# A change to a kernel

A Trainium2 kernel in raw Bass. Each change is traced through the code before it is run; then its result is given, and at the end why.

## The inputs

From the reference program:

~~~python
D_MODEL = 1024
BATCH = 1
SEQ = 1024
DEPTH = 1
N_MIXERS = 4
RMS_EPS = 1e-6
Q_BLOCK = 128
SSD_D_INNER = 2 * D_MODEL
SSD_HEAD_DIM = 64
SSD_HEADS = SSD_D_INNER // SSD_HEAD_DIM
SSD_GROUPS = 8
SSD_HEADS_PER_GROUP = SSD_HEADS // SSD_GROUPS
SSD_STATE = 128
SSD_CONV = 4
SSD_CHUNK = 128
SSD_CONV_DIM = SSD_D_INNER + 2 * SSD_GROUPS * SSD_STATE
SSD_IN_DIM = SSD_D_INNER + SSD_CONV_DIM + SSD_HEADS
SB_HEAD_DIM = 64
SB_HEADS = D_MODEL // SB_HEAD_DIM
LRU_WIDTH = 1408
LRU_BLOCKS = 16
LRU_BLOCK_DIM = LRU_WIDTH // LRU_BLOCKS
LRU_CONV = 4
LRU_C = 8.0
DIFF_HEAD_DIM = 64
DIFF_HEADS = D_MODEL // (2 * DIFF_HEAD_DIM)
ROPE_THETA = 10000.0
MOE_GROUPS = 4
MOE_EXPERTS_PER_GROUP = 8
MOE_EXPERTS = MOE_GROUPS * MOE_EXPERTS_PER_GROUP
MOE_TOP_K = 2
MOE_FF = 512
MOE_ROW_BLOCK = 128
kernel_name = 'hybrid_ssd_stickbreak_rglru_diffattn_hmoe'
~~~

The reference program's inputs, by name, type and shape:

~~~text
x: float32 [1, 1024, 1024]
positions: int32 [1, 1024]
norm_mix: float32 [1, 1024]
norm_ffn: float32 [1, 1024]
ssd_w_in: float32 [1, 1024, 6176]
ssd_conv_w: float32 [1, 4, 4096]
ssd_conv_b: float32 [1, 4096]
ssd_dt_bias: float32 [1, 32]
ssd_a_log: float32 [1, 32]
ssd_d: float32 [1, 32]
ssd_norm: float32 [1, 2048]
ssd_w_out: float32 [1, 2048, 1024]
sb_w_in: float32 [0, 1024, 3072]
sb_w_out: float32 [0, 1024, 1024]
lru_w_in: float32 [0, 1024, 2816]
lru_conv_w: float32 [0, 4, 1408]
lru_conv_b: float32 [0, 1408]
lru_w_rg: float32 [0, 16, 88, 88]
lru_b_rg: float32 [0, 16, 88]
lru_w_ig: float32 [0, 16, 88, 88]
lru_b_ig: float32 [0, 16, 88]
lru_lambda: float32 [0, 1408]
lru_w_out: float32 [0, 1408, 1024]
diff_w_in: float32 [0, 1024, 3072]
diff_q_norm: float32 [0, 64]
diff_k_norm: float32 [0, 64]
diff_lam_q1: float32 [0, 64]
diff_lam_k1: float32 [0, 64]
diff_lam_q2: float32 [0, 64]
diff_lam_k2: float32 [0, 64]
diff_sub_norm: float32 [0, 128]
diff_w_out: float32 [0, 1024, 1024]
moe_w_group: float32 [1, 1024, 4]
moe_b_group: float32 [1, 4]
moe_w_expert: float32 [1, 1024, 32]
moe_b_expert: float32 [1, 32]
moe_w_gate: float32 [1, 32, 1024, 512]
moe_w_up: float32 [1, 32, 1024, 512]
moe_w_down: float32 [1, 32, 512, 1024]
~~~

## The kernel

This version passes the check below. Parts that the changes do not touch are left out, as marked.

~~~python
from contextlib import ExitStack
import concourse.bass as bass
from concourse import mybir
ALU = mybir.AluOpType
ACT = mybir.ActivationFunctionType
AX = mybir.AxisListType
F32 = mybir.dt.float32
F32R = mybir.dt.float32r
I32 = mybir.dt.int32
U32 = mybir.dt.uint32
P = 128
EPS = 1e-6
HEAD_DIM = 64
GROUPS = 8
R = 4
STATE = 128
TAPS = 4
GCH = R * HEAD_DIM
TILES = 6
HALF = 512
UNITS = [(0, 0), (0, 1), (1, 0), (1, 1), (2, 0), (2, 1), (3, 0), (3, 1), (4, 0), (5, 0), (4, 1), (5, 1)]
NU = len(UNITS)
PLAN = {1: [11, NU + 0], 2: [NU + 1], 3: [NU + 2, NU + 3], 4: [NU + 4], 5: [NU + 5, NU + 6],
        6: [NU + 7], 7: [NU + 8, NU + 9], 8: [NU + 10]}
CYCLE = 16
FIRST_PIECES = 2 * TILES
EARLY = {1: [("wo", 2), ("wo", 3), ("wo", 4), ("wo", 5)], 4: [(3, 10), (3, 11)], 6: [(4, 12), (4, 13)],
         7: [(5, 14), (5, 15)]}
LATE = {1: [(1, 6), (1, 7)], 2: [(2, 8), (2, 9)], 8: [(0, 16), (0, 17)]}
TILE_PLACE = [0, 6, 8, 10, 12, 14]
EG = 4
EPG = 8
NE = EG * EPG
MAXB = 52
# ... lines 35 to 41 stand in the diff
    NT = T // P
    NH = GROUPS * R
    DIN = GROUPS * GCH
    XBC = DIN
    DTC = XBC + DIN + 2 * GROUPS * STATE
    CT = (DIN + 2 * GROUPS * STATE) // P
    LASTG = GROUPS - 1
    with ExitStack() as ctx:
        def sb(name, shape, dt=F32):
            return ctx.enter_context(nc.sbuf_tensor(name, shape, dt))
        def sem(name):
            return ctx.enter_context(nc.semaphore(name))
        uTh = sb("uTh", [P, KD, T], F32R)
        uTl = sb("uTl", [P, KD, T], F32R)
        wh = sb("wh", [P, 2, KD, P], F32R)
        wl = sb("wl", [P, 2, KD, P], F32R)
        raw = sb("raw", [P, 2, 512])
        woh = sb("woh", [P, 2, D], F32R)
        wol = sb("wol", [P, 2, D], F32R)
        xr = sb("xr", [P, 2, 3 + HALF])
        v = sb("v", [P, HALF])
        xbc = sb("xbc", [P, 2, 4, T])
        zs = sb("zs", [P, 2, T])
        E = sb("E", [P, 2, R, P])
        xdt = sb("xdt", [P, 2, GCH])
        xds = sb("xds", [P, 2, GCH])
        btok = sb("btok", [P, 2, P])
        cbm = sb("cbm", [P, P])
        S = sb("S", [P, 2, GCH])
        ysb = sb("ysb", [P, GCH])
        ygf = sb("ygf", [P, 2, P])
        sq = sb("sq", [P, 2, P])
        yh = sb("yh", [P, 2, P], F32R)
        yl = sb("yl", [P, 2, P], F32R)
        ms = sb("ms", [P, 2])
        rstd = sb("rstd", [P, 2])
        dtT = sb("dtT", [P, GROUPS, NT, R])
        acum = sb("acum", [P, GROUPS, NT, R])
        eac = sb("eac", [P, GROUPS, NT, R])
        dst = sb("dst", [P, GROUPS, NT, R])
        dch = sb("dch", [P, GROUPS, NT, R])
        ident = sb("ident", [P, P])
        tri = sb("tri", [P, P])
        ones = sb("ones", [P, P])
        cw = sb("cw", [P, TAPS + 1, CT])
        dsk = sb("dsk", [P, 2 * GROUPS])
        nw = sb("nw", [P, 2 * GROUPS])
        alogb = sb("alogb", [P, NH])
        dtb = sb("dtb", [P, NH])
        ssq = sb("ssq", [P, NT])
        msx = sb("msx", [P, NT])
# ... lines 93 to 102 left out
        proj_ps = [ctx.enter_context(nc.psum_tensor(f"proj{j}", [P, 512], F32)) for j in range(2)]
        tcb_ps = [ctx.enter_context(nc.psum_tensor(f"tcb{j}", [P, 4, P], F32)) for j in range(2)]
        y_ps = ctx.enter_context(nc.psum_tensor("y_ps", [P, 2, GCH], F32))
        st_ps = ctx.enter_context(nc.psum_tensor("st_ps", [P, 2, GCH], F32))
        out_ps = [ctx.enter_context(nc.psum_tensor(f"out{j}", [P, 512], F32)) for j in range(2)]
# ... lines 108 to 135 left out
        proj_done = sem("proj_done")
# ... lines 137 to 180 left out
        def wait(eng, s, G, per, add):
            if G[0] is None and G[1] * per + add <= 0:
                return
            eng.wait_ge(s, val(G, per, add))
        def pick(ap, G):
            return ap[:, bass.ds(gidx(G), 1)] if G[0] is not None else ap[:, G[1]:G[1] + 1]
        def unit_of(G, i):
            return (nxt(G), i - NU) if i >= NU else (G, i)
        def first(G):
            return G[0] is None and G[1] == 0
        def is_last(G):
            return G[0] is None and G[1] == LASTG
        def steps(G):
            last = is_last(G)
            nolater = G[0] is None and G[1] >= LASTG - 1
            plan = {c: [i for i in PLAN[c] if not (last and i >= NU)] for c in PLAN}
# ... lines 197 to 201 left out
        def groups(eng, body):
# ... lines 203 to 205 left out
            body((None, LASTG - 1))
            body((None, LASTG))
        def unit_b(plan, c):
            return plan[c][1] if len(plan[c]) > 1 else None
        def piece_wait(eng, s, G, place, extra):
            wait(eng, s, G, CYCLE, FIRST_PIECES + place + extra)
        block = ctx.enter_context(nc.Block())
# ... lines 213 to 217 left out
        def _(sp):
            xt = x.rearrange("(i p) d -> p i d", p=P)
            for i in range(NT):
                sp.dma_start(hacc[:, i, :], xt[:, i, :]).then_inc(x_loaded[i], 16)
                if i == 0:
                    sp.dma_start(wb, norm_w.partition_broadcast(P)).then_inc(consts_loaded, 16)
                    sp.dma_start(dtb[:], dt_bias.partition_broadcast(P)).then_inc(consts_loaded, 16)
                    sp.dma_start(alogb[:], a_log.partition_broadcast(P)).then_inc(consts_loaded, 16)
                    sp.dma_start(dall, d_skip.partition_broadcast(P)).then_inc(consts_loaded, 16)
                    sp.dma_start(rows[:, 0, :], conv_w.rearrange("k (n p) -> (k n) p", p=P)).then_inc(consts_loaded, 16)
                    sp.dma_start(rows[0:CT, 1, :], conv_b.rearrange("(n p) -> n p", p=P)).then_inc(consts_loaded, 16)
                    sp.dma_start(rows[CT:CT + 2 * GROUPS, 1, :], y_norm.rearrange("(n p) -> n p", p=P)
                                 ).then_inc(consts_loaded, 16)
                    sp.dma_start(wdt.rearrange("p (k n) -> p k n", k=KD),
                                 w_in[:, DTC + NH - P:DTC + NH].rearrange("(k p) n -> p k n", p=P)).then_inc(wdt_loaded, 16)
            def column(G, t):
                if t < 2:
                    return val(G, GCH, XBC + t * P)
                if t < 4:
                    return val(G, STATE, XBC + DIN + (t - 2) * GROUPS * STATE)
                return val(G, GCH, (t - 4) * P)
            def load_tile_piece(G, t, half, slot):
                src = w_in[half * 4 * P:(half + 1) * 4 * P, bass.ds(column(G, t), P)].rearrange("(k p) n -> p k n", p=P)
                sp.dma_start(raw[:, slot, :].rearrange("p (k n) -> p k n", k=4), src).then_inc(raw_loaded[slot], 16)
            def load_piece(G, what, place):
                piece_wait(sp, w_ready, G, place, -1)
                if what == "wo":
                    j = place - (0 if is_last(G) else 2)
                    row = val(G, GCH, (j // 2) * P)
                    sp.dma_start(raw[:, place % 2, :], w_out[bass.ds(row, P), (j % 2) * 512:(j % 2) * 512 + 512]
                                 ).then_inc(raw_loaded[place % 2], 16)
                else:
                    load_tile_piece(nxt(G, 2) if place >= CYCLE else nxt(G), what, place % 2, place % 2)
            def load_e(G, c):
                wait(sp, y_mm, G, NT, c - 1)
                src = acum_dram[bass.ds(val(G, NT * R, c * R), R), :].rearrange("r l -> (r l)").partition_broadcast(P)
                sp.dma_start(E[:, c % 2].rearrange("p r l -> p (r l)"), src).then_inc(e_loaded[c % 2], 16)
            for p in range(FIRST_PIECES):
                if p >= 2:
                    sp.wait_ge(w_ready, p - 1)
                load_tile_piece((None, 0), p // 2, p % 2, p % 2)
            G0 = (None, 0)
            for j in range(2):
                sp.wait_ge(acT_sb, j + 1)
                sp.dma_start(acum_dram[j * P:(j + 1) * P, :], acs[:, j, :]).then_inc(acT_stored, 16)
            sp.wait_ge(acT_stored, 32)
            load_e(G0, 0)
            load_e(G0, 1)
            for half in range(2):
                sp.wait_ge(w_ready, FIRST_PIECES + half - 1)
                load_tile_piece((None, 1), 0, half, half)
            def body(G):
                plan, early, late = steps(G)
                last = is_last(G)
                for c in range(1, 9):
                    if c < NT - 1 or not last:
                        load_e(G, c + 1)
                    for what, place in early[c] + late[c]:
                        load_piece(G, what, place)
                    if last and c == 1:
                        wait(sp, gate_steps, G, 24, 1)
                        wait(sp, conv_steps, G, 32, 32)
# ... lines 280 to 286 stand in the diff
                    sp.dma_start(u2_dram[k * P:(k + 1) * P, :], u2[:, k % 2, :]).then_inc(u2_stored[k % 2], 16)
            groups(sp, body)
            for c in MORE:
                store_u2(router_tile(True, c, 3))
            for j in range(2):
                sp.wait_ge(u2_stored[j], 16 * NT // 2)
        @block.gpsimd
        def _(pool):
            nc.gpsimd.memset(ident[:], 0.0).then_inc(const_steps, 1)
            nc.gpsimd.memset(tri[:], 1.0).then_inc(const_steps, 1)
            nc.gpsimd.memset(ones[:], 1.0).then_inc(const_steps, 1)
            nc.gpsimd.memset(mhalf[:], -0.5).then_inc(const_steps, 1)
            nc.gpsimd.memset(S[:], 0.0).then_inc(const_steps, 1)
            nc.gpsimd.memset(xr[:], 0.0).then_inc(const_steps, 1)
            pool.wait_ge(const_steps, 6)
            nc.gpsimd.affine_select(out=ident[:], in_=ident[:], compare_op=ALU.not_equal, fill=1.0, base=0,
                                    pattern=[[-1, P]], channel_multiplier=1).then_inc(const_steps, 1)
            nc.gpsimd.affine_select(out=tri[:], in_=tri[:], compare_op=ALU.is_ge, fill=0.0, base=0,
                                    pattern=[[1, P]], channel_multiplier=-1).then_inc(const_steps, 1)
            def low(dst, src, hi):
                return nc.gpsimd.tensor_tensor(dst, src, hi.bitcast(F32), ALU.subtract)
            def tile_low(t, half, slot):
                s = (t % 2, slice(half * 4, half * 4 + 4))
                low(wl[:, s[0], s[1], :], raw[:, slot, :].rearrange("p (k n) -> p k n", k=4),
                    wh[:, s[0], s[1], :]).then_inc(w_ready, 1)
            for i in range(NT):
                pool.wait_ge(msx_done, i + 1)
                nc.gpsimd.tensor_tensor(rsx[:, i:i + 1], msx[:, i:i + 1], mhalf[:, i:i + 1], ALU.pow
                                        ).then_inc(rsx_done, 1)
            for p in range(FIRST_PIECES):
                pool.wait_ge(w_hi, p + 1)
                tile_low(p // 2, p % 2, p % 2)
            def piece(G, what, place):
                piece_wait(pool, w_hi, G, place, 1)
                if what == "wo":
                    j = place - (0 if is_last(G) else 2)
                    low(wol[:, j // 2, (j % 2) * 512:(j % 2) * 512 + 512], raw[:, place % 2, :],
                        woh[:, j // 2, (j % 2) * 512:(j % 2) * 512 + 512]).then_inc(w_ready, 1)
                else:
                    tile_low(what, place % 2, place % 2)
            for place in (0, 1):
                piece((None, 0), 0, place)
            def body(G):
                plan, early, late = steps(G)
                last = is_last(G)
                for c in range(1, 9):
                    for what, place in early[c]:
                        piece(G, what, place)
                    k = c - 1
                    wait(pool, ms_done, G, NT, k + 1)
                    nc.gpsimd.tensor_tensor(rstd[:, k % 2:k % 2 + 1], ms[:, k % 2:k % 2 + 1], mhalf[:, 0:1], ALU.pow
                                            ).then_inc(rstd_done, 1)
                    for what, place in late[c]:
                        piece(G, what, place)
# ... lines 341 to 348 left out
        def _(act):
# ... lines 350 to 353 left out
            def free_slot(G, t):
                wait(act, proj_done, G, NU, (-1, 0, 2, 4, 6, 8)[t])
            act.wait_ge(const_steps, 8)
            def square_x(i):
# ... lines 358 to 360 left out
                nc.scalar.activation(junk, hacc[:, i, :], ACT.Square, accum_out=ssq[:, i:i + 1]).then_inc(sumsq_done, 1)
# ... lines 362 to 377 left out
            def copy_unit(G, i):
# ... lines 379 to 385 left out
                wait(act, proj_done, G, NU, i + 1)
                nc.scalar.activation(xr[:, half, 3:3 + HALF], proj_ps[i % 2][:], ACT.Copy).then_inc(raw_copied, 1)
            def tanh_unit(G, i, par):
# ... lines 389 to 393 left out
                else:
                    wait(act, proj_done, G, NU, i + 1)
# ... lines 396 to 407 left out
            def gated(G, k):
                wait(act, gate_steps, G, 24, 3 * k + 3)
                nc.scalar.activation(sq[:], ygf[:], ACT.Square).then_inc(sq_done, 1)
                for t in range(2):
                    nc.scalar.activation(yh[:, t, :], ygf[:, t, :], ACT.Copy, scale=nw[:, bass.ds(val(G, 2, t), 1)]
                                         ).then_inc(yhi_done, 1)
            def piece(G, what, place):
                n = FIRST_PIECES + place
                wait(act, raw_loaded[place % 2], G, 16 * CYCLE // 2, 16 * (n // 2 + 1))
                if what == "wo":
                    j = place - (0 if is_last(G) else 2)
                    nc.scalar.activation(woh[:, j // 2, (j % 2) * 512:(j % 2) * 512 + 512], raw[:, place % 2, :],
                                         ACT.Copy).then_inc(w_hi, 1)
                else:
                    H = nxt(G, 2) if place >= CYCLE else nxt(G)
                    free_slot(H, what)
                    tile_high(what, place % 2)
# ... lines 425 to 437 left out
            def row_sums():
# ... lines 439 to 443 left out
                nc.scalar.activation(dst[:].rearrange(flat), tmp[1], ACT.Exp).then_inc(cum_act, 1)
            G0 = (None, 0)
            for i in range(10):
# ... lines 447 to 465 left out
                if half == 0 and t < 4:
                    act.wait_ge(proj_done, 2 * t + 2)
# ... lines 468 to 476 left out
            for place in (0, 1):
                act.wait_ge(raw_loaded[place], 16 * (FIRST_PIECES // 2 + 1))
                act.wait_ge(proj_done, 11)
                tile_high(0, place)
# ... lines 481 to 512 left out
            def square_h(k):
                if k is None:
                    return
                wait(act, h_steps, (None, LASTG), 2 * NT, 2 * k + 2)
                if k == 0:
                    wait(act, w_ready, (None, LASTG), CYCLE, FIRST_PIECES + 4)
                else:
                    act.wait_ge(sumsq2_done, k)
                nc.scalar.activation(junk2, hacc[:, k, :], ACT.Square, accum_out=ssq[:, k:k + 1]).then_inc(sumsq2_done, 1)
# ... lines 522 to 535 left out
        def _(dve):
            vec = nc.vector
            dve.wait_ge(consts_loaded, 16 * 7)
            def mean_square_x(i):
                dve.wait_ge(sumsq_done, i + 1)
                vec.tensor_scalar(msx[:, i:i + 1], ssq[:, i:i + 1], 1.0 / D, EPS, ALU.mult, ALU.add).then_inc(msx_done, 1)
# ... lines 542 to 552 left out
            def norm_tile(i):
# ... lines 554 to 556 left out
                vec.scalar_tensor_tensor(xn[:, i % 2, :], hacc[:, i, :], rsx[:, i:i + 1], wb, ALU.mult, ALU.mult
# ... lines 558 to 618 left out
            def conv_unit(G, i):
# ... lines 620 to 622 left out
                wait(dve, unit_final, G, NU, prev + 1)
                n = 4 * i
                tile = (G, 2, t) if t < 2 else (G, 1, 2 * GROUPS + (t - 2) * GROUPS)
                def w(k):
                    return cw[:, k, bass.ds(val(*tile), 1)]
# ... lines 628 to 633 left out
            def final_unit(G, i, par):
                t, half = UNITS[i]
                cols = slice(half * HALF, half * HALF + HALF)
                wait(dve, tanh_done, G, NU, i + 1)
                if t < 4:
                    dst, src = xbc[:, par, t, cols], v[:]
                else:
                    dst, src = zs[:, t - 4, cols], proj_ps[i % 2][:]
                vec.scalar_tensor_tensor(dst, dst, 1.0, src, ALU.add, ALU.mult).then_inc(unit_final, 1)
# ... lines 643 to 653 left out
            def prep(G, c):
# ... lines 655 to 663 left out
                vec.tensor_tensor(heads(xds[:, c % 2, :]), heads(xdt[:, c % 2, :]), spread(dst, G, c), ALU.mult
# ... lines 665 to 686 left out
            def gate(G, k):
# ... lines 688 to 690 left out
                for t in range(2):
                    vec.scalar_tensor_tensor(ygf[:, t, :], xbc[:, par, t, cols], dsk[:, bass.ds(val(G, 2, t), 1)],
                                             st_ps[:, 1, t * P:(t + 1) * P], ALU.mult, ALU.add).then_inc(gate_steps, 1)
                wait(dve, gate_steps, G, 24, 3 * k + 2)
                wait(dve, unit_final, G, NU, 10 if k < 4 else 12)
                vec.tensor_tensor(ygf[:], ygf[:], zs[:, :, cols], ALU.mult).then_inc(gate_steps, 1)
            def gated_low(G, k):
                wait(dve, yhi_done, G, 2 * NT, 2 * k + 2)
                for t in range(2):
                    vec.scalar_tensor_tensor(yl[:, t, :], ygf[:, t, :], nw[:, bass.ds(val(G, 2, t), 1)],
# ... lines 701 to 705 left out
            def add_h(G, k, n):
# ... lines 707 to 709 left out
                h = hacc[:, k, j * 512:(j + 1) * 512]
# ... lines 711 to 763 left out
            def mean_square_h(k):
                if k is not None:
                    dve.wait_ge(sumsq2_done, k + 1)
                    vec.tensor_scalar(msx[:, k:k + 1], ssq[:, k:k + 1], 1.0 / D, EPS, ALU.mult, ALU.add).then_inc(ms2_done, 1)
            def norm_h(k):
# ... lines 769 to 775 left out
                vec.scalar_tensor_tensor(u2[:, k % 2, :], hacc[:, k, :], rsx[:, k:k + 1], wb2, ALU.mult, ALU.mult
# ... lines 777 to 781 left out
            vec.tensor_copy(lg[:].rearrange("p i n -> p (i n)"), proj_ps[1][:, 0:NT * NL]).then_inc(lg_done, 1)
        @block.tensor
        def _(pe):
# ... lines 785 to 793 left out
            def unit(G, i, ks=range(KD)):
# ... lines 795 to 799 left out
                if i in (0, 1):
                    wait(pe, unit_final, G, NU, i - 1)
                elif i < 10:
                    wait(pe, raw_copied, G, 8, i - 1)
                else:
                    wait(pe, unit_final, G, NU, i - 1)
# ... lines 806 to 809 left out
                if ks[-1] == KD - 1:
                    mm.then_inc(proj_done, 1)
            def tcb(G, c):
# ... lines 813 to 815 left out
                wait(pe, unit_final, H, NU, 7 if cc < 4 else 8)
# ... lines 817 to 925 left out
            def turn_h(k, j):
# ... lines 927 to 929 left out
                wait(pe, unit_final, (None, LASTG), NU, NU)
# ... lines 931 to 951 left out
def routing(nc, lg, ridx, etab, npairs, wtok, weights, xg, zero, ident, b_group, b_expert):
    NT = lg.shape[1]
    NL = EG + NE
    NTH = NT * P // P - 1
    with ExitStack() as ctx:
        def sb(name, shape, dt=F32):
            return ctx.enter_context(nc.sbuf_tensor(name, shape, dt))
        def sem(name):
            return ctx.enter_context(nc.semaphore(name))
        def psum(name, shape):
            return ctx.enter_context(nc.psum_tensor(name, shape, F32))
        biasb = sb("biasb", [P, NL])
        ones = sb("ones2", [P, P])
        below = sb("below", [P, P])
        stats = sb("stats", [P, 4, NT])
        iota_e = sb("iota_e", [P, NE])
        rev_e = sb("rev_e", [P, NE])
        iota_b = sb("iota_b", [P, MAXB])
        iota_p = sb("iota_p", [P, P])
        thr = sb("thr", [P, NTH])
        toki = sb("toki", [P, NT])
        el = sb("el", [P, NT, NE])
        ta = sb("ta", [P, NT, NE])
        tb = sb("tb", [P, 2, NT, NE])
        M = sb("M", [P, 2, NT, NE])
        A = sb("A", [P, NT, NE])
        pre = sb("pre", [P, NT + 1, NE])
        gs = sb("gs", [P, NT, EG])
        g1 = sb("g1", [P, NT, EG])
        g2 = sb("g2", [P, NT, EG])
        s8 = sb("s8", [P, 16, NT])
        sc = sb("sc", [P, 8, 2, NT])
        cmp = sb("cmp", [P, NE * NE])
        eq = sb("eq", [P, NT, MAXB])
        src = sb("src", [P, 2, NT, 2])
        extra = sb("extra", [P, NE])
        scan = sb("scan2", [P, 2, 16 + NE])
        start = sb("start", [P, NE])
        hot = sb("hot", [P, 2 * NT, P])
        vals = sb("vals", [P, 2 * NT, 2, MAXB])
        ef = sb("ef", [P, MAXB])
        nf = sb("nf", [P, 2])
        rank_ps = psum("rank_ps", [P, NT, NE])
        cnt_ps = psum("cnt_ps", [P, NE])
        tab_ps = psum("tab_ps", [P, 2, MAXB])
        loaded = sem("loaded2")
        const_steps = sem("const_steps2")
        steps = sem("steps2")
        act_exp = sem("act_exp2")
        rank_mm = sem("rank_mm")
        hot_done = sem("hot_done")
        tab_mm = sem("tab_mm")
        block = ctx.enter_context(nc.Block())
        @block.sync
# ... lines 1006 to 1015 stand in the diff
            g.memset(below[:], 1.0).then_inc(const_steps, 1)
            g.memset(ones[:], 1.0).then_inc(const_steps, 1)
            g.memset(pre[:, 0, :], 0.0).then_inc(const_steps, 1)
            g.memset(scan[:], 0.0).then_inc(const_steps, 1)
            exact = dict(allow_small_or_imprecise_dtypes=True)
            g.iota(iota_e[:], pattern=[[1, NE]], base=0, channel_multiplier=0, **exact).then_inc(const_steps, 1)
            g.iota(rev_e[:], pattern=[[-1, NE]], base=NE, channel_multiplier=0, **exact).then_inc(const_steps, 1)
            g.iota(iota_b[:], pattern=[[1, MAXB]], base=0, channel_multiplier=0, **exact).then_inc(const_steps, 1)
            g.iota(iota_p[:], pattern=[[1, P]], base=0, channel_multiplier=0, **exact).then_inc(const_steps, 1)
            g.iota(thr[:], pattern=[[P, NTH]], base=P, channel_multiplier=0, **exact).then_inc(const_steps, 1)
            g.iota(toki[:], pattern=[[P, NT]], base=0, channel_multiplier=1, **exact).then_inc(const_steps, 1)
            pool.wait_ge(const_steps, 10)
            g.affine_select(out=below[:], in_=below[:], compare_op=ALU.is_gt, fill=0.0, base=0,
                            pattern=[[1, P]], channel_multiplier=-1).then_inc(const_steps, 1)
            g.memset(ident[:], 0.0).then_inc(const_steps, 1)
            g.memset(xg[:], 0.0).then_inc(const_steps, 1)
            g.memset(zero[:], 0).then_inc(const_steps, 1)
            pool.wait_ge(const_steps, 14)
            g.affine_select(out=ident[:], in_=ident[:], compare_op=ALU.not_equal, fill=1.0, base=0,
                            pattern=[[-1, P]], channel_multiplier=1).then_inc(const_steps, 1)
        @block.scalar
        def _(act):
            act.wait_ge(steps, 7)
            nc.scalar.activation(g2[:], g1[:], ACT.Exp).then_inc(act_exp, 1)
            act.wait_ge(steps, 24)
            nc.scalar.activation(s8[:, 7, :], s8[:, 6, :], ACT.Exp).then_inc(act_exp, 1)
        @block.tensor
        def _(pe):
            pe.wait_ge(const_steps, 11)
            pe.wait_ge(steps, 29 + NT)
            flat = "p i e -> p (i e)"
            nc.tensor.matmul(rank_ps[:].rearrange(flat), below[:], A[:].rearrange(flat), start=True, stop=False)
            nc.tensor.matmul(rank_ps[:].rearrange(flat), ones[:], pre[:, 0:NT, :].rearrange(flat), start=False, stop=True)
            nc.tensor.matmul(cnt_ps[:], ones[:], pre[:, NT, :], start=True, stop=True).then_inc(rank_mm, 1)
            for n in range(2 * NT):
                if n % 4 == 0:
                    pe.wait_ge(hot_done, n // 2 + 2)
                nc.tensor.matmul(tab_ps[:].rearrange("p v b -> p (v b)"), hot[:, n, :],
                                 vals[:, n].rearrange("p v b -> p (v b)"), start=(n == 0), stop=(n == 2 * NT - 1)
                                 ).then_inc(tab_mm, 1)
        @block.vector
        def _(dve):
            vec = nc.vector
            count = [0]
            def link(ins):
                count[0] += 1
                ins.then_inc(steps, 1)
                dve.wait_ge(steps, count[0])
            def over(ap, n):
                return ap.unsqueeze(2).to_broadcast([P, NT, n])
# ... lines 1066 to 1068 left out
            dve.wait_ge(loaded, 16 * 2)
            link(vec.tensor_tensor(lg[:], lg[:], each(biasb[:], NL), ALU.add))
            gl = lg[:, :, 0:EG]
# ... lines 1072 to 1081 left out
            for g in range(EG):
                q = slice(g * EPG, (g + 1) * EPG)
                link(vec.tensor_tensor(el[:, :, q], lg[:, :, EG + g * EPG:EG + (g + 1) * EPG],
# ... lines 1085 to 1114 left out
            c3 = cmp[:, 0:NE * NTH].rearrange("p (e j) -> p e j", e=NE)
            link(vec.tensor_tensor(c3, cnt_ps[:].unsqueeze(2).to_broadcast([P, NE, NTH]),
                                   thr[:].unsqueeze(1).to_broadcast([P, NE, NTH]), ALU.is_gt))
            link(vec.tensor_reduce(extra[:], c3, AX.X, ALU.add))
            link(vec.tensor_copy(scan[:, 0, 16:16 + NE], extra[:]))
            for n in range(5):
                a, b = scan[:, n % 2, :], scan[:, (n + 1) % 2, :]
                link(vec.tensor_tensor(b[:, 16:16 + NE], a[:, 16:16 + NE], a[:, 16 - (1 << n):16 + NE - (1 << n)], ALU.add))
            incl = scan[:, 1, 16:16 + NE]
            link(vec.tensor_tensor(start[:], incl, extra[:], ALU.subtract))
            link(vec.tensor_copy(ef[:], iota_b[:]))
            c3 = cmp[:, 0:16 * NE].rearrange("p (j e) -> p j e", j=16)
            link(vec.tensor_tensor(c3, incl.unsqueeze(1).to_broadcast([P, 16, NE]),
                                   iota_b[:, 0:16].unsqueeze(2).to_broadcast([P, 16, NE]), ALU.is_le))
            link(vec.tensor_reduce(ef[:, NE:NE + 16], c3, AX.X, ALU.add))
            link(vec.tensor_scalar(ef[:], ef[:], float(NE - 1), None, ALU.min))
            link(vec.tensor_copy(etab[:], ef[:]))
            link(vec.tensor_scalar(cmp[:, 0:8], iota_b[:, 0:8], 2.0, incl[:, NE - 1:NE], ALU.mult, ALU.is_lt))
            link(vec.tensor_reduce(nf[:, 0:1], cmp[:, 0:8], AX.X, ALU.add))
            for k in range(3):
                link(vec.tensor_scalar(npairs[:, k:k + 1], nf[:, 0:1], float(NE // 2 - 1 - k), None, ALU.add))
            def wide(ap):
                return ap.unsqueeze(1).to_broadcast([P, 2, NT, NE])
            for table, at in ((wide(rank_ps[:]), 0), (wide(each(iota_e[:], NE)), 1), (wide(each(start[:], NE)), 2)):
                link(vec.tensor_tensor(tb[:], M[:], table, ALU.mult))
                link(vec.tensor_reduce(sc[:, at], tb[:], AX.X, ALU.add))
            rank, expert, first_extra, before, block_of, place = (sc[:, n].rearrange("p c i -> p (c i)") for n in range(6))
            N = 2 * NT
            c3 = cmp[:, 0:N * NTH].rearrange("p (n j) -> p n j", n=N)
            link(vec.tensor_tensor(c3, rank.unsqueeze(2).to_broadcast([P, N, NTH]),
                                   thr[:].unsqueeze(1).to_broadcast([P, N, NTH]), ALU.is_ge))
            link(vec.tensor_reduce(before, c3, AX.X, ALU.add))
            link(vec.scalar_tensor_tensor(place, before, -float(P), rank, ALU.mult, ALU.add))
            link(vec.tensor_tensor(block_of, first_extra, before, ALU.add))
            link(vec.tensor_tensor(block_of, block_of, expert, ALU.subtract))
            link(vec.tensor_scalar(block_of, block_of, float(NE - 1), None, ALU.add))
            link(vec.tensor_scalar(before, before, 0.0, None, ALU.is_gt))
            link(vec.tensor_tensor(block_of, block_of, before, ALU.mult))
            link(vec.tensor_tensor(block_of, block_of, expert, ALU.add))
            for k in range(2):
                link(vec.tensor_scalar(src[:, k, :, 0], toki[:], -PADROW, None, ALU.add))
                link(vec.tensor_scalar(src[:, k, :, 1], toki[:], 2.0, k - PADROW, ALU.mult, ALU.add))
            for q in range(4):
                n = slice(q * 4, q * 4 + 4)
                vec.tensor_tensor(hot[:, n], iota_p[:].unsqueeze(1).to_broadcast([P, 4, P]),
                                  place[:, n].unsqueeze(2).to_broadcast([P, 4, P]), ALU.is_equal).then_inc(hot_done, 1)
                e = eq[:, (q % 2) * 4:(q % 2) * 4 + 4]
                link(vec.tensor_tensor(e, iota_b[:].unsqueeze(1).to_broadcast([P, 4, MAXB]),
                                       block_of[:, n].unsqueeze(2).to_broadcast([P, 4, MAXB]), ALU.is_equal))
                vec.tensor_tensor(vals[:, n], e.unsqueeze(2).to_broadcast([P, 4, 2, MAXB]),
                                  src[:].rearrange("p c i v -> p (c i) v")[:, n].unsqueeze(3).to_broadcast([P, 4, 2, MAXB]),
# ... lines 1166 to 1192 stand in the diff
    KF = FF // P
    NT = hacc.shape[1]
    T = NT * P
    RING = 4
    with ExitStack() as ctx:
        def sb(name, shape, dt=F32):
            return ctx.enter_context(nc.sbuf_tensor(name, shape, dt))
        def sem(name):
            return ctx.enter_context(nc.semaphore(name))
        def psum(name, shape):
            return ctx.enter_context(nc.psum_tensor(name, shape, F32))
        wh = sb("gu_hi", [P, RING, 2 * FF], F32R)
        wl = sb("gu_lo", [P, RING, 2 * FF], F32R)
        xTh = sb("xTh", [P, 2, KD, P], F32R)
        xTl = sb("xTl", [P, 2, KD, P], F32R)
        hid = sb("hid", [P, FF])
        hT = sb("hT", [P, 2, KF, P])
        yb = sb("yb", [P, 2, D])
        gidx = sb("gidx", [P, 2, 1], I32)
        sidx = sb("sidx", [P, 2, 1], I32)
        gtmp = sb("gtmp", [P, 2, 1], I32)
        stmp = sb("stmp", [P, 2, 1], I32)
        held = sb("held", [P, 2, 1], I32)
        tp = [psum(f"tp3_{j}", [P, 4, P]) for j in range(2)]
        g_ps = psum("g_ps", [P, FF])
        u_ps = psum("u_ps", [P, FF])
        hT_ps = psum("hT_ps", [P, KF, P])
        y_ps = [psum(f"y3_{j}", [P, 512]) for j in range(2)]
        y2 = [weights.gu[j // 2][:].rearrange("p a k f -> p (a k f)")[:, (j % 2) * 2 * D:(j % 2 + 1) * 2 * D]
              .rearrange("p (c d) -> p c d", c=2) for j in range(4)]
        w_hi = sem("w_hi3")
        w_lo = sem("w_lo3")
        w_used = sem("w_used3")
        d_used = sem("d_used")
        gidx_done = sem("gidx_done")
        sidx_done = sem("sidx_done")
        gathered = [sem(f"gathered{b}") for b in range(2)]
        scattered = [sem(f"scattered{b}") for b in range(2)]
        turned = sem("turned3")
        xT_hi = sem("xT_hi3")
        xT_lo = sem("xT_lo3")
        silu_done = sem("silu_done")
        hid_done = sem("hid_done")
        hT_mm = sem("hT_mm")
        hT_done = sem("hT_done3")
        y_mm = sem("y_mm3")
        y_done = sem("y_done3")
        y2_loaded = [sem(f"y2_loaded{j}") for j in range(4)]
        comb = sem("comb")
        out_stored = sem("out_stored")
        def val(p, b, per, add):
# ... lines 1244 to 1249 left out
        def wait(eng, s, p, b, per, add):
            if p[0] is None and val(p, b, per, add) <= 0:
                return
            eng.wait_ge(s, val(p, b, per, add))
# ... lines 1254 to 1263 left out
        block = ctx.enter_context(nc.Block())
        @block.sync
        def _(sp):
            def body(p, last):
                if p[0] is None and p[1] == 0:
                    return
                for b in range(2):
                    e = sp.value_load(etab[0:1, bass.ds(val(p, b, 1, 0), 1)], min_val=0, max_val=NE - 1)
                    for j in range(8):
                        wait(sp, w_lo, p, b, 8, j + 1 - 16)
                        weights.load(sp, e, b, j)
                    if p[0] is not None or b == 1:
                        load_down(p, b - 1)
            def load_down(p, b):
                e = sp.value_load(etab[0:1, bass.ds(val(p, b, 1, 0), 1)], min_val=0, max_val=NE - 1)
                for k in range(KF):
# ... lines 1280 to 1283 left out
                    weights.load(sp, e, b % 2, 8 + k)
# ... lines 1285 to 1290 left out
            for i in range(NT + 3):
# ... lines 1292 to 1295 left out
                if i >= 3:
                    sp.wait_ge(comb, 2 * (i - 2))
                    sp.dma_start(ov[:, i - 3, :], hacc[:, i - 3, :]).then_inc(out_stored, 16)
            sp.wait_ge(out_stored, 16 * NT)
        @block.gpsimd
        def _(pool):
            g = nc.gpsimd
            last_token, last_row = pool.to_reg(T - 1), pool.to_reg(2 * T - 1)
            def gather(p, b, ahead):
                par = (b + ahead) % 2
                wait(pool, turned, p, b, 2, 2 * (ahead - 1))
                g.tensor_copy(gtmp[:, par, :], ridx[:, 0, bass.ds(val(p, b, 1, ahead), 1)]).then_inc(gidx_done, 1)
# ... lines 1308 to 1311 left out
                g.indirect_dma_start(xg[:, par, :], None, u2_dram,
                                     bass.IndirectOffsetOnAxis(gidx[:, par, :].bitcast(U32), 0),
                                     bounds_check=last_token, oob_is_err=False).then_inc(gathered[par], 16)
            def scatter(p, b):
                wait(pool, scattered[b], p, 0, 8, 0)
                g.tensor_copy(stmp[:, b, :], ridx[:, 1, bass.ds(val(p, b, 1, 0), 1)]).then_inc(sidx_done, 1)
# ... lines 1318 to 1322 left out
                g.indirect_dma_start(y_dram, bass.IndirectOffsetOnAxis(sidx[:, b, :].bitcast(U32), 0), yb[:, b, :], None,
# ... lines 1324 to 1338 left out
        def _(act):
# ... lines 1340 to 1344 left out
            def split(p, b, j):
                act.wait_ge(weights.loaded[b][j], val(p, 0, 8, 16))
                wait(act, w_used, p, b, 8, j + 1 - RING)
                nc.scalar.activation(wh[:, j % RING, :], weights.gate_up(b, j), ACT.Copy).then_inc(w_hi, 1)
# ... lines 1349 to 1364 left out
        def _(pe):
# ... lines 1366 to 1374 left out
            def gate_up(p, b):
                wait(pe, xT_lo, p, b, 2, 2)
                wait(pe, hid_done, p, b, 1, 0)
                for j in range(8):
                    ps = (g_ps, u_ps)[j % 2]
                    wait(pe, w_lo, p, b, 8, j + 1)
                    for i in range(2):
                        k = j // 2 * 2 + i
                        f = slice(i * FF, (i + 1) * FF)
                        nc.tensor.matmul(ps[:], xTl[:, b, k, :], wh[:, j % RING, f], start=(k == 0), stop=False)
                        nc.tensor.matmul(ps[:], xTh[:, b, k, :], wl[:, j % RING, f], start=False, stop=False)
                        mm = nc.tensor.matmul(ps[:], xTh[:, b, k, :], wh[:, j % RING, f], start=False, stop=(k == KD - 1))
                    mm.then_inc(w_used, 1)
# ... lines 1388 to 1394 left out
            def down(p, b):
                wait(pe, hT_done, p, b, 1, 1)
                for k in range(KF):
                    pe.wait_ge(weights.loaded[b][8 + k], val(p, 0, 8, 16))
                    for j in range(2):
                        if k == 0:
                            wait(pe, y_done, p, b, 2, j - 1)
                        mm = nc.tensor.matmul(y_ps[j][:], hT[:, b, k, :], weights.d[b][:, k, j * 512:(j + 1) * 512],
# ... lines 1403 to 1407 left out
            def body(p, last):
                for b in range(2):
                    gate_up(p, b)
# ... lines 1411 to 1420 left out
        def _(dve):
# ... lines 1422 to 1425 left out
                    wait(dve, xT_hi, p, b, 2, 2 * ahead + j + 1)
                    vec.tensor_tensor(xTl[:, par, 4 * j:4 * j + 4, :], tp[j][:], xTh[:, par, 4 * j:4 * j + 4, :].bitcast(F32),
                                      ALU.subtract).then_inc(xT_lo, 1)
            def split(p, b, j):
                wait(dve, w_hi, p, b, 8, j + 1)
                vec.tensor_tensor(wl[:, j % RING, :], weights.gate_up(b, j), wh[:, j % RING, :].bitcast(F32), ALU.subtract
                                  ).then_inc(w_lo, 1)
            def y_out(p, b):
                wait(dve, scattered[b], p, 0, 8, 0)
                for j in range(2):
                    wait(dve, y_mm, p, b, 2, j + 1)
                    vec.tensor_copy(yb[:, b, j * 512:(j + 1) * 512], y_ps[j][:]).then_inc(y_done, 1)
            def body(p, last):
                for b in range(2):
                    for j in range(RING, 8):
                        split(p, b, j)
                    if b == 0 or not last:
                        for j in range(RING):
                            split(*((p, 1) if b == 0 else (shifted(p, 1), 0)), j)
                        turn_x(p, b, 1)
                    wait(dve, silu_done, p, b, 1, 1)
                    wait(dve, w_used, p, b, 8, 8)
                    vec.tensor_tensor(hid[:], hid[:], u_ps[:], ALU.mult).then_inc(hid_done, 1)
                    if b == 1:
                        y_out(p, 0)
                    elif p[0] is not None or p[1]:
                        y_out(shifted(p, -1), 1)
                    wait(dve, hT_mm, p, b, 1, 1)
                    wait(dve, y_mm, p, b, 2, -2)
                    vec.tensor_copy(hT[:, b], hT_ps[:]).then_inc(hT_done, 1)
            for j in range(RING):
                split(FIRST, 0, j)
            turn_x(FIRST, 0, 0)
            y_out(pairs(dve, body, peeled=2), 1)
            for i in range(NT):
                dve.wait_ge(y2_loaded[i % 4], 16 * (i // 4 + 1))
                for c in range(2):
                    if c:
                        dve.wait_ge(comb, 2 * i + 1)
                    vec.scalar_tensor_tensor(hacc[:, i, :], y2[i % 4][:, c, :], wtok[:, c, i:i + 1], hacc[:, i, :],
                                             ALU.mult, ALU.add).then_inc(comb, 1)
def layer(nc, x, norm_mix, norm_ffn, ssd_w_in, ssd_conv_w, ssd_conv_b, ssd_dt_bias, ssd_a_log, ssd_d, ssd_norm,
          ssd_w_out, moe_w_group, moe_b_group, moe_w_expert, moe_b_expert, moe_w_gate, moe_w_up, moe_w_down, out):
    T, D = x.shape[1:]
    with ExitStack() as ctx:
        hacc = ctx.enter_context(nc.sbuf_tensor("hacc", [P, T // P, D], F32))
        ridx = ctx.enter_context(nc.sbuf_tensor("ridx", [P, 2, MAXB], I32))
        etab = ctx.enter_context(nc.sbuf_tensor("etab", [P, MAXB], I32))
        npairs = ctx.enter_context(nc.sbuf_tensor("npairs", [P, 3], I32))
        wtok = ctx.enter_context(nc.sbuf_tensor("wtok", [P, 2, T // P], F32))
        acum_dram = nc.dram_tensor("acum_dram", [GROUPS * R * (T // P), P], F32).ap()
# ... lines 1477 to 1488 stand in the diff
        "ssd_norm", "ssd_w_out", "moe_w_group", "moe_b_group", "moe_w_expert", "moe_b_expert", "moe_w_gate",
        "moe_w_up", "moe_w_down"]
_OUTS = [((1, 1024, 1024), "float32")]
def kernel(**inputs):
    import numpy as _np
    import concourse.bacc as _bacc
    from concourse import mybir as _mybir
    from concourse.bass_utils import run_bass_kernel_spmd as _run
    nc = _bacc.Bacc("TRN2", target_bir_lowering=False, num_devices=1)
    arrays, args = {}, []
    for name in _INS:
        a = _np.ascontiguousarray(inputs[name])
        arrays[f"in_{name}_dram"] = a
        args.append(nc.dram_tensor(f"in_{name}_dram", a.shape, _mybir.dt.from_np(a.dtype), kind="ExternalInput").ap())
    for i, (shape, dtype) in enumerate(_OUTS):
        dt = _mybir.dt.from_np(_np.dtype(dtype))
        args.append(nc.dram_tensor(f"out_{i}_dram", shape, dt, kind="ExternalOutput").ap())
    layer(nc, *args)
    r = _run(nc, [arrays], core_ids=[0])
    return r.results[0]["out_0_dram"]
~~~

## The check

Each version is built for the chip and then run in the instruction-level simulator with its race detector on. The run must end, and the outputs must be finite and agree with the reference within bounds. A version can fail by a data race, a semaphore race, a deadlock, NaN or inf, wrong values, a read of memory that it has not written, or a refusal by the build. The simulator fills memory that was never written with NaN and refuses most reads of bytes that still belong to an earlier tile.

## Change 1, to the kernel above

~~~diff
--- before.py
+++ after.py
@@ -35,7 +35,34 @@
 PADROW = 8192.0
 def bcast(ap, shape):
     return ap.to_broadcast(shape)
-def mamba(nc, hacc, lg, x, norm_w, w_in, conv_w, conv_b, dt_bias, a_log, d_skip, y_norm, w_out, acum_dram,
+NPC = 12
+class Weights:
+    def __init__(self, nc, ctx, w_gate, w_up, w_down):
+        _, D, FF = w_gate.shape
+        self.src = w_gate, w_up, w_down
+        self.shape = [P, 2, D // P, FF]
+        with ExitStack() as place:
+            self.gu = [place.enter_context(nc.sbuf_tensor(f"w_gu{b}", self.shape, F32)) for b in range(2)]
+        self.loaded = [[ctx.enter_context(nc.semaphore(f"w_loaded{b}_{j}")) for j in range(NPC)] for b in range(2)]
+    def keep(self, nc, ctx):
+        _, FF, D = self.src[2].shape
+        for b in range(2):
+            ctx.enter_context(nc.sbuf_tensor(f"place_gu{b}", self.shape, F32))
+        self.d = [ctx.enter_context(nc.sbuf_tensor(f"w_d{b}", [P, FF // P, D], F32)) for b in range(2)]
+    def load(self, sp, e, b, j):
+        if j < 8:
+            n = j // 2
+            src = self.src[j % 2][bass.ds(e, 1)].rearrange("e (p k) f -> p (e k) f", p=P)[:, 2 * n:2 * n + 2, :]
+            dst = self.gu[b][:, j % 2, 2 * n:2 * n + 2, :]
+        else:
+            n = j - 8
+            src = self.src[2][bass.ds(e, 1)].rearrange("e (p k) d -> p (e k) d", p=P)[:, n:n + 1, :]
+            dst = self.d[b][:, n:n + 1, :]
+        sp.dma_start(dst, src).then_inc(self.loaded[b][j], 16)
+    def gate_up(self, b, j):
+        n = j // 2
+        return self.gu[b][:, j % 2, 2 * n:2 * n + 2, :].rearrange("p k f -> p (k f)")
+def mamba(nc, hacc, lg, weights, x, norm_w, w_in, conv_w, conv_b, dt_bias, a_log, d_skip, y_norm, w_out, acum_dram,
           norm2_w, w_group, w_expert, u2_dram):
     T, D = x.shape
     KD = D // P
@@ -280,7 +307,14 @@
                         sp.dma_start(wb2, norm2_w.partition_broadcast(P)).then_inc(router_loaded, 16)
                         sp.dma_start(wr[:, :, 0:EG], w_group.rearrange("(k p) n -> p k n", p=P)).then_inc(router_loaded, 16)
                         sp.dma_start(wr[:, :, EG:NL], w_expert.rearrange("(k p) n -> p k n", p=P)).then_inc(router_loaded, 16)
+                    if last and c >= 2:
+                        load_first_experts(c)
                     store_u2(router_tile(last, c, 3))
+            def load_first_experts(c):
+                if c == 2:
+                    wait(sp, proj_done, (None, LASTG), NU, NU)
+                for n in range(3 * (c - 2), min(3 * (c - 1), 16)):
+                    weights.load(sp, n // 8, n // 8, n % 8)
             def store_u2(k):
                 if k is not None:
                     sp.wait_ge(u2_done, k + 1)
@@ -1006,10 +1040,9 @@
         def _(sp):
             sp.dma_start(biasb[:, 0:EG], b_group.partition_broadcast(P)).then_inc(loaded, 16)
             sp.dma_start(biasb[:, EG:NL], b_expert.partition_broadcast(P)).then_inc(loaded, 16)
-            for j in range(NPC):
-                weights.load(sp, 0, 0, j)
-            for j in range(NPC):
-                weights.load(sp, 1, 1, j)
+            for b in range(2):
+                for j in range(8, NPC):
+                    weights.load(sp, b, b, j)
         @block.gpsimd
         def _(pool):
             g = nc.gpsimd
@@ -1166,27 +1199,6 @@
                                   ALU.mult).then_inc(hot_done, 1)
             dve.wait_ge(tab_mm, 2 * NT)
             link(vec.tensor_scalar(ridx[:], tab_ps[:], PADROW, None, ALU.add))
-NPC = 12
-class Weights:
-    def __init__(self, nc, ctx, w_gate, w_up, w_down):
-        _, D, FF = w_gate.shape
-        self.src = w_gate, w_up, w_down
-        self.gu = [ctx.enter_context(nc.sbuf_tensor(f"w_gu{b}", [P, 2, D // P, FF], F32)) for b in range(2)]
-        self.d = [ctx.enter_context(nc.sbuf_tensor(f"w_d{b}", [P, FF // P, D], F32)) for b in range(2)]
-        self.loaded = [[ctx.enter_context(nc.semaphore(f"w_loaded{b}_{j}")) for j in range(NPC)] for b in range(2)]
-    def load(self, sp, e, b, j):
-        if j < 8:
-            n = j // 2
-            src = self.src[j % 2][bass.ds(e, 1)].rearrange("e (p k) f -> p (e k) f", p=P)[:, 2 * n:2 * n + 2, :]
-            dst = self.gu[b][:, j % 2, 2 * n:2 * n + 2, :]
-        else:
-            n = j - 8
-            src = self.src[2][bass.ds(e, 1)].rearrange("e (p k) d -> p (e k) d", p=P)[:, n:n + 1, :]
-            dst = self.d[b][:, n:n + 1, :]
-        sp.dma_start(dst, src).then_inc(self.loaded[b][j], 16)
-    def gate_up(self, b, j):
-        n = j // 2
-        return self.gu[b][:, j % 2, 2 * n:2 * n + 2, :].rearrange("p k f -> p (k f)")
 def experts(nc, hacc, ridx, etab, npairs, wtok, weights, xg, zero, ident, u2_dram, y_dram, out):
     _, D, FF = weights.src[0].shape
     KD = D // P
@@ -1477,12 +1489,13 @@
         u2_dram = nc.dram_tensor("u2_dram", [T, D], F32).ap()
         y_dram = nc.dram_tensor("y_dram", [2 * T, D], F32).ap()
         lg = ctx.enter_context(nc.sbuf_tensor("lg", [P, T // P, EG + NE], F32))
-        mamba(nc, hacc, lg, x[0], norm_mix[0], ssd_w_in[0], ssd_conv_w[0], ssd_conv_b[0], ssd_dt_bias[0], ssd_a_log[0],
+        weights = Weights(nc, ctx, moe_w_gate[0], moe_w_up[0], moe_w_down[0])
+        mamba(nc, hacc, lg, weights, x[0], norm_mix[0], ssd_w_in[0], ssd_conv_w[0], ssd_conv_b[0], ssd_dt_bias[0], ssd_a_log[0],
               ssd_d[0], ssd_norm[0], ssd_w_out[0], acum_dram, norm_ffn[0], moe_w_group[0], moe_w_expert[0], u2_dram)
         xg = ctx.enter_context(nc.sbuf_tensor("xg", [P, 2, D], F32))
         zero = ctx.enter_context(nc.sbuf_tensor("zero", [P, 1], I32))
         ident = ctx.enter_context(nc.sbuf_tensor("ident2", [P, P], F32))
-        weights = Weights(nc, ctx, moe_w_gate[0], moe_w_up[0], moe_w_down[0])
+        weights.keep(nc, ctx)
         routing(nc, lg, ridx, etab, npairs, wtok, weights, xg, zero, ident, moe_b_group[0], moe_b_expert[0])
         experts(nc, hacc, ridx, etab, npairs, wtok, weights, xg, zero, ident, u2_dram, y_dram, out[0])
 _INS = ["x", "norm_mix", "norm_ffn", "ssd_w_in", "ssd_conv_w", "ssd_conv_b", "ssd_dt_bias", "ssd_a_log", "ssd_d",
~~~

### Trace

1. Hunks in the diff's order.
- Top of file: `NPC` and `Weights` move up. `__init__` allocates `gu` inside `with ExitStack() as place`, so both buffers are released when the constructor ends. `keep` allocates `place_gu0`, `place_gu1` and `d`. `mamba` takes `weights`.
- `mamba` SP body: `load_first_experts(c)` for the last group with c >= 2, touching `gu`, `proj_done` and `weights.loaded`.
- `routing` SP: only pieces 8..11 of each expert are loaded there.
- The old `Weights` is removed.
- `layer`: `Weights(...)` is built after `lg` and before `mamba`. `weights.keep` comes after `xg`, `zero` and `ident2`.

2. Sizes. `self.shape = [P, 2, D // P, FF]` is [128, 2, 8, 512] fp32, or 32768 bytes per partition. `uTh` is [128, 8, 1024], also 32768, and so is `uTl`. Let X be the offset following `lg`. The two `gu` buffers take X..X+32768 and X+32768..X+65536 and are then freed. The first two allocations of `mamba` are `uTh` and `uTl`, which take the same two ranges. The constructor therefore relies on scoped reuse of the space.

3. Can the early loads overwrite `uTh`/`uTl` while the projections still read them? At c == 2 SP executes `wait(sp, proj_done, (None, LASTG), NU, NU)`. With NU = 12 and LASTG = 7 the threshold is 7·12+12 = 96. PE increments once per unit by `mm.then_inc(proj_done, 1)` at the last k, over 8 groups of 12 units, so 96 is the final projection. The increment rides on the matmul, and the Trainium skill's PSUM page says engine-attached updates fire on completion; matmuls also finish in program order. Projection reads are over. Whether some late view (`u2`, `wb2`, `wr`, the turned h) lies in these bytes is decided in left-out lines. The printed wait for `wb2`/`wr` names `gate_steps` and `conv_steps`, and `square_h(0)` waits on `w_ready`; neither settles the remaining views. This stays open.

4. Can the new wait hang? PLAN puts unit 11 of the last group at c = 1, and `plan` drops i >= NU for the last group. SP reaches the wait at c = 2 after issuing `load_e(G, 3)`, plus everything for c = 1, including the wo pieces. PLAN's only remaining unit is 11, and its tile pieces (places 14, 15) were loaded in the previous group's c = 7. Its PE wait is `unit_final` at 7·12+10, which ACT and DVE supply. Nothing printed there depends on later SP work, so no cycle appears.

5. Loop trips of `load_first_experts`: c = 2 gives n = 0,1,2; c = 4 gives 6,7,8, with 8 becoming expert 1 piece 0; c = 7 gives 15; c = 8 gives range(18, 16), empty. All 16 gate/up pieces are issued once, each with its own semaphore raised to 16. `routing` adds j = 8..11 for both experts. `split` on ACT waits `val(p, 0, 8, 16)` = 16 in the first pair, so counts match the previous ones.

6. Names. `self.d` is created in `keep`, and the first use of `self.d` in `load` is in `routing`, afterwards. The `loaded` semaphores live in the outer `ctx`, so they persist. The load moves HBM to SBUF with the same fp32 patterns as before, legal for an SP DMA.

7. What holds the `gu` bytes after `mamba`? When `mamba` returns, its stack is released and the next offset is X again. The order in `layer` is:
`xg = ... [P, 2, D]`, 8192 bytes: X..X+8192.
`zero`, 4 bytes plus any padding, then `ident2`, 512 bytes: starting at X+8192.
Then `weights.keep(nc, ctx)`: `place_gu0` begins at about X+8.7 KB, not at X.
The placeholders protect `gu` only if they land on the same addresses, yet three tensors were allocated before them. `weights.gu[0]` still names X..X+32768, which includes all of `xg`. An allocator growing from the other end gives the same overlap, because both start from the same mark.

8. Which pieces are hit? `gu[0][:, 0, 0:2, :]` is piece 0, the first 4096 bytes; piece 2 is `gu[0][:, 0, 2:4, :]`, the next 4096. Those are `xg[:, 0, :]` and `xg[:, 1, :]`. `zero` and `ident2` fall into piece 4, beginning at 8192.

9. Who writes `xg`? In `routing`, Pool runs `g.memset(xg[:], 0.0).then_inc(const_steps, 1)`, and memsets `ident` and `zero` likewise. Its only waits before that are `pool.wait_ge(const_steps, 10)`. Is there an order between the SP DMA of pieces 0, 2, 4 and these memsets? The completion semaphores are `weights.loaded[0][0]`, `[2]`, `[4]`; the first printed wait on them is ACT's `split` in `experts`. The end of SP's program in `mamba` waits only `u2_stored[j]`, a different DMA's semaphore. The DMA page of the Trainium skill says completion is not FIFO per issuing engine. A block end joining the engines would not wait for this DMA's receipt either. So between the two writes to the same bytes no wait names the DMA's own semaphore.

10. Suppose the DMAs have landed in practice: the memset then zeroes pieces 0 and 2 of expert 0, and the gather in `experts` writes `xg[:, par, :]` while ACT and DVE read `weights.gate_up(0, 0)` and `(0, 2)`. Those are further conflicts, and expert 0's gate weights would be wrong. Both stem from the same overlap and come later.

11. `gu[1]`, X+32768..X+65536: covered by `place_gu0` (to about X+41.5 KB) and `place_gu1` (to about X+74.2 KB). `d` and the tensors of `routing` lie beyond that, so expert 1 is untouched. The shift adds no space: `keep` allocates what the old constructor did, in the same position.

12. Weighing. The projection side is ordered by `proj_done` >= 96, with a left-out alias unsettled. The overlap of `xg` with `gu[0]` follows from the allocation order on every schedule, and no wait before the Pool memset names the early DMA's own semaphore. The race detector should report it at that memset, before any output is compared; corrupted weights rank second.

Verdict before the run: it fails with a data race (chance of passing: 5 in 100).

### Result

The version read memory that it had not written, or went out of bounds.

~~~text
RuntimeError: Attempt to read data for sbuf tensor w_gu0 (id: 12) accessed memory that's potentially conflicting with
  - xg (line 1495, 
~~~

## Trying a fix

Step 7 found this: `xg` is allocated before `weights.keep(nc, ctx)`, so it takes the first 8192 bytes of `w_gu0`, the two names in the message. The placeholders must take the mark that `mamba` releases, so `keep` has to come before `xg`, `zero` and `ident2`.

~~~diff
--- before.py
+++ after.py
@@ -1493,8 +1493,8 @@
         mamba(nc, hacc, lg, weights, x[0], norm_mix[0], ssd_w_in[0], ssd_conv_w[0], ssd_conv_b[0], ssd_dt_bias[0], ssd_a_log[0],
               ssd_d[0], ssd_norm[0], ssd_w_out[0], acum_dram, norm_ffn[0], moe_w_group[0], moe_w_expert[0], u2_dram)
+        weights.keep(nc, ctx)
         xg = ctx.enter_context(nc.sbuf_tensor("xg", [P, 2, D], F32))
         zero = ctx.enter_context(nc.sbuf_tensor("zero", [P, 1], I32))
         ident = ctx.enter_context(nc.sbuf_tensor("ident2", [P, P], F32))
-        weights.keep(nc, ctx)
         routing(nc, lg, ridx, etab, npairs, wtok, weights, xg, zero, ident, moe_b_group[0], moe_b_expert[0])
         experts(nc, hacc, ridx, etab, npairs, wtok, weights, xg, zero, ident, u2_dram, y_dram, out[0])
~~~

Both `gu` buffers and both placeholders now start at the offset after `lg`, so `xg`, `zero`, `ident2` and the routing tensors lie beyond them. The total is unchanged, and `d` is still allocated before routing loads it. The placeholders are never written. What remains is a late view of `mamba` in the bytes of `uTh` or `uTl`, which rests on left-out lines; the wait for the last projection suggests that those bytes are free then. Chance of passing: 88 in 100.

The patched version passed the check.

The run confirms the forecast: with `keep` ahead of `xg`, the refused read is gone and the outputs agree; the version was not run on a chip. The patch cures the overlap, adds no wait and gives up none of the early loads. The printed code shows no second place to mend. The try's remark on late views of `mamba` over `uTh` and `uTl` rests on left-out lines; the pass reports no conflict there.

## Why change 1 failed

The rule that decides the case is in the check's terms: a read through one tensor's name can be refused when its bytes are in use under another's. A shared address alone does not bring the refusal. In the patched version `w_gu0` shares its bytes with `place_gu0`, which nothing writes, and the version passes, whereas `xg` is written by Pool. Before the change, both `gu` buffers were entered on the outer `ctx` after `ident2` and stayed allocated through `experts`, so nothing allocated later could share their bytes.

A chip would be harmed: by the code, gate weights loaded by DMA share bytes with a buffer that Pool zeroes and fills with tokens.

The trace in hindsight. Steps 7 and 8 reached the cause with correct byte counts. Step 12 chose the wrong symptom: "The race detector should report it at that memset". No race was the reported failure; a refused read was.

Step 9 supported the race with "A block end joining the engines would not wait for this DMA's receipt either", which no printed line shows. Missing waits in the printed code did not establish what the detector would report first.

Step 10 had the kind of access that decides, a read of `weights.gate_up(0, 0)` in bytes that `xg` owns, but treated it only as further conflicts and wrong weights. The check names refused reads among its failures, so such a read should have been weighed ahead of wrong values.

The reuse of the bytes of `uTh` and `uTl` remains in the patched version, ordered for projection reads by `proj_done` at 96.

To carry over. When a tensor's scope is closed and its addresses are reserved again later by placeholders, check that nothing is allocated between the shared mark and the placeholders. If something is, and it is written in the shared bytes, find the first read through the old name, since this check can refuse such a read.
